# A change to a kernel

A Trainium2 kernel in raw Bass. Each change is traced through the code before it is run; then its result is given, and at the end why.

## The inputs

From the reference program:

~~~python
D_MODEL = 1024
BATCH = 1
SEQ = 1024
DEPTH = 1
CHUNK = 64
N_MIXERS = 2
D_FF = 2816
N_Q_HEADS = 16
N_KV_HEADS = 4
HEAD_DIM = 64
GQA_GROUP = N_Q_HEADS // N_KV_HEADS
Q_DIM = N_Q_HEADS * HEAD_DIM
KV_DIM = N_KV_HEADS * HEAD_DIM
QKV_DIM = Q_DIM + 2 * KV_DIM
WINDOW = 128
WINDOW_CHUNKS = WINDOW // CHUNK
N_PREV_CHUNKS = WINDOW_CHUNKS - 1
KEY_SPAN = WINDOW_CHUNKS * CHUNK
EXPAND = 2
D_INNER = EXPAND * D_MODEL
SSM_HEAD_DIM = 64
SSM_HEADS = D_INNER // SSM_HEAD_DIM
SSM_GROUPS = 8
HEADS_PER_GROUP = SSM_HEADS // SSM_GROUPS
D_STATE = 128
CONV_WIDTH = 4
CONV_DIM = D_INNER + 2 * SSM_GROUPS * D_STATE
IN_PROJ_DIM = D_INNER + CONV_DIM + SSM_HEADS
DT_MIN = 0.001
DT_MAX = 0.1
NORM_EPS = 1e-6
kernel_name = "hybrid_swa_sink_mamba2_macaron"
_drawn_inputs = setup_inputs
def setup_inputs(seed: int = 0) -> dict:
    key = jax.random.key(seed)
    ks = iter(jax.random.split(key, 40))
    n_attn = (DEPTH + N_MIXERS - 1) // N_MIXERS
    n_ssm = (DEPTH + N_MIXERS - 2) // N_MIXERS
    f32 = jnp.float32
    def nrm(shape, fan_in):
        return jax.random.normal(next(ks), shape, f32) * fan_in ** -0.5
    def gain(shape):
        return 1.0 + 0.02 * jax.random.normal(next(ks), shape, f32)
    def small(shape, s=0.01):
        return s * jax.random.normal(next(ks), shape, f32)
    x = jax.random.normal(next(ks), (BATCH, SEQ, D_MODEL), f32)
    u = jax.random.uniform(next(ks), (n_ssm, SSM_HEADS), f32)
    dt0 = jnp.exp(u * (math.log(DT_MAX) - math.log(DT_MIN)) + math.log(DT_MIN))
    dt_bias = dt0 + jnp.log(-jnp.expm1(-dt0))
    a_log = jnp.log(jax.random.uniform(next(ks), (n_ssm, SSM_HEADS), f32, 1.0, 16.0))
    return {
        "x": x,
        "ffn1_norm": gain((DEPTH, D_MODEL)),
        "ffn1_w_gate": nrm((DEPTH, D_MODEL, D_FF), D_MODEL),
        "ffn1_w_up": nrm((DEPTH, D_MODEL, D_FF), D_MODEL),
        "ffn1_w_down": nrm((DEPTH, D_FF, D_MODEL), D_FF),
        "mix_norm": gain((DEPTH, D_MODEL)),
        "ffn2_norm": gain((DEPTH, D_MODEL)),
        "ffn2_w_gate": nrm((DEPTH, D_MODEL, D_FF), D_MODEL),
        "ffn2_w_up": nrm((DEPTH, D_MODEL, D_FF), D_MODEL),
        "ffn2_w_down": nrm((DEPTH, D_FF, D_MODEL), D_FF),
        "attn_w_qkv": nrm((n_attn, D_MODEL, QKV_DIM), D_MODEL),
        "attn_b_qkv": small((n_attn, QKV_DIM)),
        "attn_sinks": small((n_attn, N_Q_HEADS), 0.5),
        "attn_w_o": nrm((n_attn, Q_DIM, D_MODEL), Q_DIM),
        "attn_b_o": small((n_attn, D_MODEL)),
        "ssm_w_in": nrm((n_ssm, D_MODEL, IN_PROJ_DIM), D_MODEL),
        "ssm_conv_w": nrm((n_ssm, CONV_WIDTH, CONV_DIM), CONV_WIDTH),
        "ssm_conv_b": small((n_ssm, CONV_DIM)),
        "ssm_dt_bias": dt_bias,
        "ssm_a_log": a_log,
        "ssm_d": gain((n_ssm, SSM_HEADS)),
        "ssm_norm": gain((n_ssm, D_INNER)),
        "ssm_w_out": nrm((n_ssm, D_INNER, D_MODEL), D_INNER),
        "final_norm": gain((D_MODEL,)),
    }
def setup_inputs(seed=0):
    import zlib
    import numpy as np
    out = dict(_drawn_inputs(seed))
    spreads = {}
    factors = {'ffn1_norm': 6.908,
     'mix_norm': 8.0,
     'ffn2_norm': 21.663,
     'attn_b_qkv': 5.3,
     'attn_sinks': 8.0,
     'attn_b_o': 46.32,
     'final_norm': 8.441}
    for name, (base, spread) in spreads.items():
        noise = np.random.default_rng([zlib.crc32(name.encode()), seed]).standard_normal(out[name].shape)
        drawn = base * np.exp(spread * noise) if base else spread * noise
        out[name] = __import__('jax').numpy.asarray(drawn.astype(out[name].dtype))
    for name, factor in factors.items():
        out[name] = (out[name] * factor).astype(out[name].dtype)
    return out
~~~

## The kernel

This version passes the check below. Parts that the changes do not touch are left out, as marked.

~~~python
from contextlib import ExitStack
import concourse.bass as bass
from concourse import mybir
P = 128
T, D, F = 1024, 1024, 2816
TT, KD = T // P, D // P
HALF = 512
GROUP = 2 * P
GROUPS = F // GROUP
HEADS, KV_HEADS, DH, CHUNK = 16, 4, 64, 64
# ... lines 11 to 16 stand in the diff
QKV_UNITS = 4 + 10
O_UNITS = 32
R_FFN1 = 0
R_QKV = R_FFN1 + GROUPS * DOWN_UNITS
R_O = R_QKV + 2 * QKV_UNITS
R_FFN2 = R_O + 2 * O_UNITS
S_FFN1 = 0
S_QKV = S_FFN1 + 6 * GROUPS
S_O = S_QKV + 24
S_FFN2 = S_O + 16
U_FFN1, U_FFN2 = 0, 4 * GROUPS
N_FFN1, N_MIX, N_FFN2, N_FINAL = 0, TT, 2 * TT, 3 * TT
# ... lines 29 to 37 left out
def qkv_done(n):
    half, j = divmod(n, 12)
    return R_QKV + half * QKV_UNITS + (4 if j < 2 else 4 + j - 1)
# ... lines 41 to 51 stand in the diff
        return nc.alloc_sbuf_tensor_at(name, shape, dt, offset=place[region] + skip)
    x_res = sb("x_res", "x", [P, TT, D])
    hT = sb("hT", "hT", [P, 2, KD, T], F32R)
# ... lines 55 to 58 left out
    stage_d = sb("stage_d", "stage_d", [P, 2, D])
    stage_qkv = sb("stage_qkv", "stage_g", [P, 2, KD, P])
    a_T = sb("a_T", "act", [P, 2, 2, T], F32R)
# ... lines 62 to 68 stand in the diff
    k_T = sb("k_T", "stage_u", [P, 2, T])
    v_at = sb("v_at", "act", [P, 2 * TT, KV_DIM])
    probs = sb("probs", "hn", [P, 4, 4, P])
    probs_T = sb("probs_T", "tmp", [P, 2, 4 * P], skip=4096)
    b_o_row = sb("b_o_row", "tmp", [P, D], skip=4096)
    ident = sb("ident", "rest", [P, P])
    v_bias = sb("v_bias", "rest", [P, KV_DIM], skip=512)
    stat = sb("stat", "rest", [P, 6, 4], skip=1536)
    SS, VAR, RVAR, R0, CORR, RSTD = range(6)
# ... lines 78 to 87 left out
    with ctx:
        def sem(name):
            return ctx.enter_context(nc.semaphore(name))
        def bank(name):
            return ctx.enter_context(nc.psum_tensor(name, [P, HALF], F32))
        banks = [bank(f"bank{n}") for n in range(8)]
        x_loaded = [sem(f"x_loaded{t}") for t in range(TT)]
        norm_w_loaded = sem("norm_w_loaded")
        bias_loaded = sem("bias_loaded")
        gate_up_loaded = sem("gate_up_loaded")
        down_loaded = sem("down_loaded")
# ... lines 99 to 105 stand in the diff
        split_done = sem("split_done")
        gate_up_done = sem("gate_up_done")
        gate_up_free = sem("gate_up_free")
# ... lines 109 to 111 left out
        ring_full = sem("ring_full")
        ring_free = sem("ring_free")
        square_done = sem("square_done")
        var_done = sem("var_done")
        root_done = sem("root_done")
        rstd_done = sem("rstd_done")
        weighted = sem("weighted")
        hn_done = sem("hn_done")
        turned = sem("turned")
# ... lines 121 to 143 left out
        def _(sp):
            def row_of(vector):
                return vector.rearrange("(o n) -> o n", o=1).broadcast_to([P, D])
            def load_norm(vector, norms_before):
                if norms_before:
                    sp.wait_ge(weighted, norms_before)
                sp.dma_start(norm_w[:, :], row_of(vector)).then_inc(norm_w_loaded, 16)
            def load_gate_up(gate, up, column):
                sp.dma_start(stage_g[:, :, :], gate[:, bass.ds(column, GROUP)].rearrange("(k p) c -> p k c", p=P)
                             ).then_inc(gate_up_loaded, 16)
                sp.dma_start(stage_u[:, :, :], up[:, bass.ds(column, GROUP)].rearrange("(k p) c -> p k c", p=P)
                             ).then_inc(gate_up_loaded, 16)
# ... lines 156 to 158 left out
            def load_groups(gate, up, down, s0):
                with sp.Fori(0, GROUPS - 1) as i:
                    sp.wait_ge(split_done, i * 6 + (s0 + 4))
                    load_gate_up(gate, up, i * GROUP + GROUP)
                    sp.wait_ge(split_done, i * 6 + (s0 + 6))
                    load_down(down, i * GROUP + GROUP)
            def load_x(t):
# ... lines 166 to 174 stand in the diff
            bk = b_qkv[HEADS * DH:HEADS * DH + KV_DIM].rearrange("(i p) -> p i", i=2)
            bv = b_qkv[HEADS * DH + KV_DIM:].rearrange("(o n) -> o n", o=1)
            sk = sinks.rearrange("(o i s j e) -> o e i s j", o=1, i=2, s=2, j=2)
            with nc.allow_non_contiguous_dma(reason="a few hundred words of biases and sinks"):
                for s in range(2):
                    for i in range(2):
                        sp.dma_start(q_bias[64 * s:64 * s + 64, i, :], bq[s][:, i, :]).then_inc(bias_loaded, 16)
                    sp.dma_start(sink_raw[64 * s:64 * s + 64, :, :, :],
                                 sk[:, s].broadcast_to([64, 2, 2, 2])).then_inc(bias_loaded, 16)
                sp.dma_start(k_bias[:, :], bk).then_inc(bias_loaded, 16)
            sp.dma_start(v_bias[:, :], bv.broadcast_to([P, KV_DIM])).then_inc(bias_loaded, 16)
            load_groups(ffn1_w_gate, ffn1_w_up, ffn1_w_down, S_FFN1)
            load_norm(mix_norm, N_MIX)
            def load_qkv(n):
                sp.wait_ge(split_done, S_QKV - 2 if n < 2 else S_QKV + n - 1)
# ... lines 190 to 196 left out
            def load_wo(m):
                sp.wait_ge(split_done, S_QKV if m < 2 else S_O + m - 1)
                i, e = divmod(m % 8, 4)
                for s in range(2):
                    sp.dma_start(stage_d[64 * s:64 * s + 64, m % 2, :], wo_view[i, s, e]).then_inc(wo_loaded[m % 2], 16)
# ... lines 202 to 205 left out
            sp.wait_ge(a_ready, U_FFN2)
            sp.dma_start(b_o_row[:, :], row_of(b_o)).then_inc(b_o_loaded, 16)
# ... lines 208 to 212 left out
            sp.wait_ge(scores_done, 32)
            load_gate_up(ffn2_w_gate, ffn2_w_up, 0)
            sp.wait_ge(split_done, S_FFN2)
            load_down(ffn2_w_down, 0)
            load_groups(ffn2_w_gate, ffn2_w_up, ffn2_w_down, S_FFN2)
# ... lines 218 to 226 stand in the diff
            pool.wait_ge(ident_ready, 1)
            pool.affine_select(out=ident[:, :], in_=ident[:, :], compare_op=ALU.not_equal, fill=1.0,
                               base=0, pattern=[[-1, P]], channel_multiplier=1).then_inc(ident_ready, 1)
# ... lines 230 to 240 stand in the diff
            for t in range(TT):
                pool.wait_ge(ring_free, RING + R_QKV - 2 * (TT - 1 - t))
                weigh(N_MIX + t)
            pool.wait_ge(b_o_loaded, 16)
            for t in range(TT):
                pool.wait_ge(square_done, N_MIX + t + 1)
                pool.tensor_tensor(x_res[:, t, :], x_res[:, t, :], b_o_row[:, :], ALU.add).then_inc(b_o_added, 1)
            pool.wait_ge(ring_full, R_QKV)
            pool.memset(v_at[0:64, 0, :], 0.0).then_inc(v_zeroed, 1)
            for b in range(32):
# ... lines 251 to 254 left out
                pool.tensor_tensor(probs[:, b % 4], probs[:, b % 4],
                                   soft_inv[:, b % 4, :].rearrange("p (j o) -> p j o", o=1).broadcast_to([P, 4, P]),
                                   ALU.mult).then_inc(probs_ready, 1)
            pool.wait_ge(probs_turned, 32)
            for t in range(4):
                pool.wait_ge(ring_free, RING + R_O + O_UNITS)
                weigh(N_FFN2 + t)
# ... lines 262 to 270 stand in the diff
                mm = None
                for n, ((w_hi, w_lo), (m_hi, m_lo)) in enumerate(parts):
# ... lines 273 to 283 left out
            def turn(m):
                if m in (N_FFN1, N_MIX):
                    pe.wait_ge(ident_ready, 2) if m == N_FFN1 else pe.wait_ge(gate_up_free, 2 + U_FFN2)
                if m == N_FFN2:
                    pe.wait_ge(o_ready, 32)
                if m >= 1:
                    pe.wait_ge(hT_ready, m)
# ... lines 291 to 304 stand in the diff
                    if n >= 4 - len(pending):
                        turn(pending[n - (4 - len(pending))])
            def gate_up_unit(u0, s0, i, f, half, next_group=0):
                n = i * 4 + (u0 + 4 * next_group + 2 * f + half)
                pe.wait_ge(split_done, i * 6 + (s0 + 6 * next_group + 2 * f + 2))
                pe.wait_ge(gate_up_free, n + 1)
                gate_up(f, half).then_inc(gate_up_done, 1)
            def down_unit(r0, u0, s0, i, t, dh):
                d = 2 * t + dh
                if d == 0:
                    pe.wait_ge(split_done, i * 6 + (s0 + 6))
                if dh == 0 and t % 4 == 0:
                    pe.wait_ge(a_ready, i * 4 + (u0 + 3 + t // 4))
                pe.wait_ge(ring_free, i * DOWN_UNITS + (r0 + d + 1))
                three_passes(banks[4 + (r0 + d) % RING][:, :],
                             [((a_T[:, 0, f, t * P:(t + 1) * P], a_T[:, 1, f, t * P:(t + 1) * P]),
                               (w[:, 4 + f, 0, dh * HALF:(dh + 1) * HALF], w[:, 4 + f, 1, dh * HALF:(dh + 1) * HALF]))
                              for f in range(2)], True, True).then_inc(ring_full, 1)
            def swiglu(r0, u0, s0, m_next):
# ... lines 324 to 332 left out
                gate_up_unit(u0, s0, i, 0, 1)
                gate_up_unit(u0, s0, i, 1, 0)
                gate_up_unit(u0, s0, i, 1, 1)
# ... lines 336 to 343 stand in the diff
            pe.wait_ge(hT_ready, N_FFN1 + TT)
            swiglu(R_FFN1, U_FFN1, S_FFN1, N_MIX)
            def v_unit(half, j):
                r = R_QKV + half * QKV_UNITS + j
                if j == 0:
                    pe.wait_ge(hT_ready, N_MIX + 4 * half + 4)
                    pe.wait_ge(split_done, S_QKV + 12 * half + 2)
                pe.wait_ge(ring_free, r + 1)
                t = 4 * half + j
                slots = slice(QKV_SLOT[0], QKV_SLOT[1] + 1, QKV_SLOT[1] - QKV_SLOT[0])
                three_passes(banks[4 + r % RING][:, 0:KV_DIM],
                             [((hT[:, 0, k, t * P:(t + 1) * P], hT[:, 1, k, t * P:(t + 1) * P]),
                               (w_k[:, slots, 0, k, :], w_k[:, slots, 1, k, :]))
                              for k in range(KD)], True, True).then_inc(ring_full, 1)
# ... lines 358 to 367 left out
            def o_unit(half, n):
                g, rest = divmod(n, 8)
                j, dh = divmod(rest, 2)
                t = 4 * half + j
                r = R_O + half * O_UNITS + n
                if rest == 0:
                    pe.wait_ge(split_done, S_O + 2 * (4 * half + g) + 2)
                pe.wait_ge(o_ready, 16 * half + 8 * (g // 2) + 2 * j + 2)
                pe.wait_ge(ring_free, r + 1)
                three_passes(banks[4 + r % RING][:, :],
                             [((hT[:, 0, 2 * g + f, t * P:(t + 1) * P], hT[:, 1, 2 * g + f, t * P:(t + 1) * P]),
                               (w[:, o_slots(4 * half + g)[f], 0, dh * HALF:(dh + 1) * HALF],
                                w[:, o_slots(4 * half + g)[f], 1, dh * HALF:(dh + 1) * HALF]))
                              for f in range(2)], True, True).then_inc(ring_full, 1)
# ... lines 382 to 401 left out
            def turn_probs(u):
                for s in range(2):
                    b = 2 * u + s
                    pe.wait_ge(probs_ready, b + 1)
                    if b >= 2:
                        pe.wait_ge(o_ready, b - 1)
                    else:
                        pe.wait_ge(hT_ready, N_MIX + TT)
                    for block_ in range(4):
                        mm = pe.transpose(banks[2 + s][:, block_ * P:(block_ + 1) * P], probs[:, b % 4, block_, :], ident[:, :])
                    mm.then_inc(probs_turned, 1)
            def times_v(u):
                half, i, j = u // 8, u % 8 // 4, u % 4
                for s in range(2):
# ... lines 416 to 421 left out
                    for cc in range(2):
                        c = 2 * (4 * half + j) + cc
                        mm = pe.matmul(banks[2 + s][:, cc * 256:(cc + 1) * 256], v_at[:, c, i * P:(i + 1) * P],
                                       probs_T[:, s, cc * 256:(cc + 1) * 256], start=True, stop=True)
# ... lines 426 to 433 stand in the diff
            for j in range(4):
                v_unit(1, j)
            tile = 2
            for u in range(8):
# ... lines 438 to 445 left out
                tile += 1
                if u >= 1:
# ... lines 448 to 473 stand in the diff
        def _(act):
            def hi_of(stage, slot_view):
                act.activation(slot_view, stage, ACT.Copy).then_inc(hi_done, 1)
            def hi_gate_up(f):
                hi_of(stage_g[:, :, f * P:(f + 1) * P], w_k[:, f, 0])
                hi_of(stage_u[:, :, f * P:(f + 1) * P], w_k[:, 2 + f, 0])
# ... lines 480 to 496 stand in the diff
                act.wait_ge(turned, m + 1)
                for q in range(2):
                    act.activation(hT[:, 0, 4 * q:4 * q + 4, t * P:(t + 1) * P],
                                   banks[2 + q][:, :].rearrange("p (k c) -> p k c", k=4), ACT.Copy
                                   ).then_inc(hT_hi_done, 1)
            def hidden(u0, i, f, half):
                n = i * 4 + (u0 + 2 * f + half)
                act.wait_ge(gate_up_done, n + 1)
                act.wait_ge(gate_up_free, n + 1)
                act.activation(silu_g[:, half, :], banks[2 * half][:, :], ACT.Silu).then_inc(silu_done, 1)
                act.wait_ge(gate_up_free, n + 3)
                act.activation(a_T[:, 0, f, half * HALF:(half + 1) * HALF], a_full[:, half, :], ACT.Copy
                               ).then_inc(a_hi_done, 1)
            def swiglu(r0, u0, l0):
                with act.Fori(0, GROUPS - 1) as i:
                    hidden(u0, i, 0, 0)
                    hidden(u0, i, 0, 1)
                    act.wait_ge(gate_up_loaded, i * 32 + 32 * (l0 + 2))
# ... lines 515 to 519 left out
                    act.wait_ge(ring_full, i * DOWN_UNITS + (r0 + DOWN_UNITS))
                    hi_down()
# ... lines 522 to 537 stand in the diff
            swiglu(R_FFN1, U_FFN1, 0)
            loads = [0, 0]
            def hi_qkv(n):
                loads[n % 2] += 32 if QKV_TILES[n % 12][0] == "q" else 16
                act.wait_ge(qkv_loaded[n % 2], loads[n % 2])
                if n < 3:
                    act.wait_ge(ring_full, R_QKV) if n == 2 else act.wait_ge(gate_up_done, U_FFN2)
                else:
                    act.wait_ge(ring_full, qkv_done(n - 3))
                hi_of(stage_qkv[:, n % 2], w_k[:, QKV_SLOT[n % 3], 0])
            for n in range(2):
# ... lines 549 to 560 stand in the diff
                    act.activation(v_at[64:128, 2 * t, :], v_at[0:64, 2 * t + 1, :], ACT.Copy).then_inc(v_shifted, 1)
                    if t < TT - 1:
                        act.activation(v_at[0:64, 2 * t + 2, :], v_at[64:128, 2 * t + 1, :], ACT.Copy
# ... lines 564 to 568 left out
            def exps(u):
                half, i, j = u // 8, u % 8 // 4, u % 4
                for s in range(2):
# ... lines 572 to 575 left out
                    else:
                        act.wait_ge(turned, N_MIX + TT)
# ... lines 578 to 594 left out
            def take_outputs(u):
                half, i, j = u // 8, u % 8 // 4, u % 4
                t = 4 * half + j
                for s in range(2):
                    b = 2 * u + s
                    rows = slice(64 * s, 64 * s + 64)
                    act.wait_ge(pv_done, b + 1)
                    act.activation(
                        hT[rows, 0, 4 * i:4 * i + 4, t * P:(t + 1) * P].rearrange("p e (c q) -> p e c q", c=2),
                        banks[2 + s][rows, :].rearrange("p (c e q) -> p e c q", c=2, e=4), ACT.Copy
                    ).then_inc(o_hi_done, 1)
            def hi_wo(m):
                g = m // 2
                act.wait_ge(wo_loaded[m % 2], 32 * (m // 2 + 1))
                slot = o_slots(g)[m % 2]
                if g == 0:
                    act.wait_ge(ring_full, qkv_done(21 + m))
                elif g == 1:
                    act.wait_ge(scores_done, 16) if slot == 0 else act.wait_ge(ring_full, qkv_done(23))
                elif slot == 4 and g == 5:
                    act.wait_ge(scores_done, 32)
                else:
                    act.wait_ge(ring_full, R_O + 8 * (g - 1))
                hi_of(stage_d[:, m % 2, :], w[:, slot, 0, :])
            hi_qkv(15)
            for u in range(8):
# ... lines 621 to 625 left out
                for n in SPLIT_AHEAD[u]:
# ... lines 627 to 634 stand in the diff
                take_probs(u - 1)
# ... lines 636 to 661 stand in the diff
            act.wait_ge(ring_full, R_FFN2)
            hi_down()
# ... lines 664 to 670 stand in the diff
            def step(ins):
                steps[0] += 1
                ins.then_inc(dve_step, 1)
                dve.wait_ge(dve_step, steps[0])
            def lo_of(n, stage, hi, lo):
                dve.wait_ge(hi_done, n + 1)
                dve.tensor_tensor(lo, stage, hi.bitcast(F32), ALU.subtract).then_inc(split_done, 1)
            def lo_gate_up(n, f):
                lo_of(n, stage_g[:, :, f * P:(f + 1) * P], w_k[:, f, 0], w_k[:, f, 1])
                lo_of(n + 1, stage_u[:, :, f * P:(f + 1) * P], w_k[:, 2 + f, 0], w_k[:, 2 + f, 1])
# ... lines 681 to 701 stand in the diff
                    dve.wait_ge(hT_hi_done, 2 * m + q + 1)
                    ins = dve.tensor_tensor(hT[:, 1, 4 * q:4 * q + 4, t * P:(t + 1) * P],
                                            banks[2 + q][:, :].rearrange("p (k c) -> p k c", k=4),
                                            hT[:, 0, 4 * q:4 * q + 4, t * P:(t + 1) * P].bitcast(F32), ALU.subtract)
                ins.then_inc(hT_ready, 1)
            def hidden(u0, i, f, half):
                n = i * 4 + (u0 + 2 * f + half)
                dve.wait_ge(silu_done, n + 1)
                dve.tensor_tensor(a_full[:, half, :], silu_g[:, half, :], banks[2 * half + 1][:, :], ALU.mult
                                  ).then_inc(gate_up_free, 1)
# ... lines 712 to 715 left out
            def add_to_x(r, bank_, t, dh, factor):
                dve.wait_ge(ring_full, r + 1)
                cols = x_res[:, t, dh * HALF:(dh + 1) * HALF]
                dve.scalar_tensor_tensor(out=cols, in0=banks[4 + bank_][:, :], scalar=factor, in1=cols,
                                         op0=ALU.mult, op1=ALU.add).then_inc(ring_free, 1)
# ... lines 721 to 723 left out
            def swiglu(r0, u0, s0):
                with dve.Fori(0, GROUPS - 1) as i:
# ... lines 726 to 735 left out
                    lo_down(i * 6 + (s0 + 10))
# ... lines 737 to 752 stand in the diff
            for cc in range(2):
                dve.tensor_scalar(neg_sink[:, :, :, 2 * cc:2 * cc + 2], sink_raw[:, :, :, :], -1.0, None, ALU.mult
                                  ).then_inc(sink_ready, 1)
# ... lines 756 to 767 stand in the diff
                dve.wait_ge(ring_full, r + 1)
                src = banks[4 + r % RING][:, :]
# ... lines 770 to 775 left out
                ins.then_inc(ring_free, 1)
            for t in range(TT):
                add_down(R_FFN1, GROUPS - 1, t)
# ... lines 779 to 791 stand in the diff
                take_qk(0, n)
# ... lines 793 to 804 left out
            def inverses(u):
                for s in range(2):
# ... lines 807 to 810 left out
                    dve.reciprocal(soft_inv[:, b % 4, :], soft[:, SUM, b % 4, :]).then_inc(inv_done, 1)
            def take_outputs(u):
                half, i, j = u // 8, u % 8 // 4, u % 4
                t = 4 * half + j
                for s in range(2):
                    b = 2 * u + s
                    rows = slice(64 * s, 64 * s + 64)
                    dve.wait_ge(o_hi_done, b + 1)
                    def heads(v):
                        return hT[rows, v, 4 * i:4 * i + 4, t * P:(t + 1) * P].rearrange("p e (c q) -> p e c q", c=2)
                    dve.tensor_tensor(heads(1), banks[2 + s][rows, :].rearrange("p (c e q) -> p e c q", c=2, e=4),
                                      heads(0).bitcast(F32), ALU.subtract).then_inc(o_ready, 1)
            def lo_wo(m):
                slot = o_slots(m // 2)[m % 2]
                lo_of(S_O + m, stage_d[:, m % 2, :], w[:, slot, 0, :], w[:, slot, 1, :])
# ... lines 826 to 832 stand in the diff
                maxima(u)
                if u >= 2:
                    take_outputs(u - 2)
# ... lines 836 to 839 left out
                for n in SPLIT_AHEAD[u]:
# ... lines 841 to 848 stand in the diff
                take_outputs(u - 2)
# ... lines 850 to 854 left out
                add_o(0, n + 2)
                add_o(0, n + 3)
# ... lines 857 to 891 stand in the diff
    "attn_w_qkv": [D, HEADS * DH + 2 * KV_DIM], "attn_b_qkv": [HEADS * DH + 2 * KV_DIM], "attn_sinks": [HEADS],
    "attn_w_o": [HEADS * DH, D], "attn_b_o": [D], "final_norm": [D],
}
def kernel(**inputs):
# ... lines 896 to 902 stand in the diff
        args.append(nc.dram_tensor(f"in_{name}", shape, F32, kind="ExternalInput").ap())
    args.append(nc.dram_tensor("out_dram", [T, D], F32, kind="ExternalOutput").ap())
# ... lines 905 to 907 left out
~~~

## The check

Each version is built for the chip and then run in the instruction-level simulator with its race detector on. The run must end, and the outputs must be finite and agree with the reference within bounds. A version can fail by a data race, a semaphore race, a deadlock, NaN or inf, wrong values, a read of memory that it has not written, or a refusal by the build. The simulator fills memory that was never written with NaN and refuses most reads of bytes that still belong to an earlier tile.

## Change 1, to the kernel above

~~~diff
--- before.py
+++ after.py
@@ -11,6 +11,7 @@
 KV_DIM = KV_HEADS * DH
 EPS = 1e-6
 RING = 4
+TURN_LAG = 3
 F32, F32R = mybir.dt.float32, mybir.dt.float32r
 ALU, ACT, AX = mybir.AluOpType, mybir.ActivationFunctionType, mybir.AxisListType
 DOWN_UNITS = 2 * TT
@@ -41,11 +42,11 @@
 def trunk(nc, x, ffn1_norm, ffn1_w_gate, ffn1_w_up, ffn1_w_down, mix_norm, ffn2_norm,
           ffn2_w_gate, ffn2_w_up, ffn2_w_down, w_qkv, b_qkv, sinks, w_o, b_o, final_norm, out):
     ctx = ExitStack()
-    base = 16512
+    base = -(-nc.sbuf_base // 64) * 64
     place = {}
     at = base
     for name, size in (("x", 32), ("hT", 64), ("w", 48), ("stage_g", 8), ("stage_u", 8),
-                       ("stage_d", 8), ("act", 16), ("tmp", 8), ("hn", 8), ("norm_w", 4), ("rest", 2)):
+                       ("stage_d", 8), ("act", 16), ("tmp", 8), ("hn", 16), ("norm_w", 4), ("rest", 2)):
         place[name] = at
         at += size * 1024
     def sb(name, region, shape, dt=F32, skip=0):
@@ -62,7 +63,7 @@
     silu_g = sb("silu_g", "tmp", [P, 2, HALF])
     a_full = sb("a_full", "tmp", [P, 2, HALF], skip=4096)
     junk = sb("junk", "tmp", [P, D])
-    hn = sb("hn", "hn", [P, 2, D])
+    hn = sb("hn", "hn", [P, 4, D])
     norm_w = sb("norm_w", "norm_w", [P, D])
     q_T = {key: sb(f"q_T{key[0]}{key[1]}", "w", [P, HALF // CHUNK, 4, CHUNK], skip=slot * 8192)
            for key, slot in Q_SLOT.items()}
@@ -99,7 +100,7 @@
         qkv_loaded = [sem(f"qkv_loaded{s}") for s in range(2)]
         wo_loaded = [sem(f"wo_loaded{s}") for s in range(2)]
         b_o_loaded = sem("b_o_loaded")
-        stored = [sem(f"stored{s}") for s in range(2)]
+        stored = [sem(f"stored{s}") for s in range(4)]
         ident_ready = sem("ident_ready")
         sink_ready = sem("sink_ready")
         hi_done = sem("hi_done")
@@ -166,9 +167,10 @@
                 sp.dma_start(x_res[:, t, :], x[t * P:(t + 1) * P, :]).then_inc(x_loaded[t], 16)
             load_x(0)
             load_norm(ffn1_norm, 0)
-            load_x(1)
+            for t in range(1, 3):
+                load_x(t)
             load_gate_up(ffn1_w_gate, ffn1_w_up, 0)
-            for t in range(2, TT):
+            for t in range(3, TT):
                 load_x(t)
             load_down(ffn1_w_down, 0)
             bq = b_qkv[0:HEADS * DH].rearrange("(i s e p) -> s p i e", i=2, s=2, e=4)
@@ -218,9 +220,9 @@
             load_norm(final_norm, N_FINAL)
             for t in range(TT):
                 sp.wait_ge(hn_done, N_FINAL + t + 1)
-                sp.dma_start(out[t * P:(t + 1) * P, :], hn[:, t % 2, :]).then_inc(stored[t % 2], 16)
-            for s in range(2):
-                sp.wait_ge(stored[s], 16 * TT // 2)
+                sp.dma_start(out[t * P:(t + 1) * P, :], hn[:, t % 4, :]).then_inc(stored[t % 4], 16)
+            for s in range(4):
+                sp.wait_ge(stored[s], 16 * TT // 4)
         @block.gpsimd
         def _(pool):
             pool.memset(ident[:, :], 0.0).then_inc(ident_ready, 1)
@@ -230,11 +232,9 @@
             def weigh(m):
                 t = m % TT
                 pool.wait_ge(norm_w_loaded, 16 * (m // TT + 1))
-                if m >= N_FINAL + 2:
-                    pool.wait_ge(stored[m % 2], 16 * ((m - N_FINAL) // 2))
-                elif m >= 2:
-                    pool.wait_ge(turned, m - 1)
-                pool.tensor_tensor(hn[:, m % 2, :], x_res[:, t, :], norm_w[:, :], ALU.mult).then_inc(weighted, 1)
+                if m >= 4:
+                    pool.wait_ge(turned, m - 3)
+                pool.tensor_tensor(hn[:, m % 4, :], x_res[:, t, :], norm_w[:, :], ALU.mult).then_inc(weighted, 1)
             for t in range(TT):
                 pool.wait_ge(x_loaded[t], 16)
                 weigh(N_FFN1 + t)
@@ -262,9 +262,6 @@
             for t in range(4, TT):
                 pool.wait_ge(ring_free, RING + R_FFN2 - 2 * (TT - 1 - t))
                 weigh(N_FFN2 + t)
-            for t in range(TT):
-                pool.wait_ge(ring_free, RING + R_FFN2 + GROUPS * DOWN_UNITS - 2 * (TT - 1 - t))
-                weigh(N_FINAL + t)
         @block.tensor
         def _(pe):
             def three_passes(psum, parts, first, last):
@@ -291,14 +288,15 @@
                 pe.wait_ge(hn_done, m + 1)
                 for k in range(KD):
                     mm = pe.transpose(banks[2 + k // 4][:, (k % 4) * P:(k % 4 + 1) * P],
-                                      hn[:, m % 2, k * P:(k + 1) * P], ident[:, :])
+                                      hn[:, m % 4, k * P:(k + 1) * P], ident[:, :])
                 mm.then_inc(turned, 1)
             def first_gate_up(u0, s0, m0, pending):
                 pe.wait_ge(hT_ready, m0 + 4)
-                pe.wait_ge(split_done, s0 + 2)
                 pe.wait_ge(gate_up_free, u0 + 1)
                 pieces = [(bank_, slot, ks) for bank_, slot in ((0, 0), (1, 2)) for ks in ((0, 4), (4, 8))]
                 for n, (bank_, slot, (k0, k1)) in enumerate(pieces):
+                    if k0 == 0:
+                        pe.wait_ge(split_done, s0 + 1 + n // 2)
                     mm = three_passes(banks[bank_][:, :], columns(slot, 0, range(k0, k1)), k0 == 0, k1 == KD)
                     if n == 3:
                         mm.then_inc(gate_up_done, 1)
@@ -336,8 +334,8 @@
                 for t in range(TT):
                     for dh in range(2):
                         down_unit(r0, u0, s0, i, t, dh)
-                    if m_next is not None and t >= 2:
-                        turn(m_next + t - 2)
+                    if m_next is not None and t >= TURN_LAG:
+                        turn(m_next + t - TURN_LAG)
             for t in range(4):
                 turn(N_FFN1 + t)
             first_gate_up(U_FFN1, S_FFN1, N_FFN1, [N_FFN1 + t for t in range(4, TT)])
@@ -426,8 +424,8 @@
                     mm.then_inc(pv_done, 1)
             for j in range(4):
                 v_unit(0, j)
-                if j in (1, 3):
-                    turn(N_MIX + 6 + j // 2)
+                if j < TURN_LAG:
+                    turn(N_MIX + TT - TURN_LAG + j)
             for j in range(2, 12):
                 qk_unit(0, j)
             pe.wait_ge(hT_ready, N_MIX + TT)
@@ -448,26 +446,24 @@
                     times_v(u - 1)
             for u in range(8, 16):
                 scores(u)
-                o_unit(0, 4 * (u - 8)) if u > 8 else None
-                o_unit(0, 4 * (u - 8) + 1) if u > 8 else None
+                o_unit(0, 4 * (u - 8))
+                o_unit(0, 4 * (u - 8) + 1)
                 turn_probs(u - 1)
-                if u == 8:
-                    o_unit(0, 0)
-                    o_unit(0, 1)
                 o_unit(0, 4 * (u - 8) + 2)
                 o_unit(0, 4 * (u - 8) + 3)
                 times_v(u - 1)
-            turn_probs(15)
             for n in range(4):
                 o_unit(1, n)
+            turn_probs(15)
+            for n in range(4, 8):
+                o_unit(1, n)
             times_v(15)
-            for n in range(4, 32):
+            for n in range(8, 32):
                 o_unit(1, n)
-                if n in (11, 15, 19, 23):
-                    turn(N_FFN2 + (n - 11) // 4)
-                if n in (29, 31):
-                    turn(N_FFN2 + 4 + (n - 29) // 2)
-            first_gate_up(U_FFN2, S_FFN2, N_FFN2, [N_FFN2 + 6, N_FFN2 + 7])
+                if n in (15, 18, 21, 24):
+                    turn(N_FFN2 + (n - 15) // 3)
+            turn(N_FFN2 + 4)
+            first_gate_up(U_FFN2, S_FFN2, N_FFN2, [N_FFN2 + t for t in range(5, TT)])
             pe.wait_ge(hT_ready, N_FFN2 + TT)
             swiglu(R_FFN2, U_FFN2, S_FFN2, None)
         @block.scalar
@@ -480,17 +476,21 @@
             def hi_down():
                 for f in range(2):
                     hi_of(stage_d[:, f, :], w[:, 4 + f, 0, :])
-            def norm_front(m):
+            def square(m):
                 if m >= 4:
                     act.wait_ge(rstd_done, m - 3)
+                if m >= 1:
+                    act.wait_ge(square_done, m)
                 act.activation(junk[:, :], x_res[:, m % TT, :], ACT.Square,
                                accum_out=stat[:, SS, m % 4:m % 4 + 1]).then_inc(square_done, 1)
-                act.wait_ge(var_done, m + 1)
-                act.activation(stat[:, R0, m % 4:m % 4 + 1], stat[:, RVAR, m % 4:m % 4 + 1],
-                               ACT.Sqrt).then_inc(root_done, 1)
+            def root(m, tiles=1):
+                act.wait_ge(var_done, m + tiles)
+                act.activation(stat[:, R0, m % 4:m % 4 + tiles], stat[:, RVAR, m % 4:m % 4 + tiles],
+                               ACT.Sqrt).then_inc(root_done, tiles)
+            def scale(m):
                 act.wait_ge(rstd_done, m + 1)
                 act.wait_ge(weighted, m + 1)
-                act.activation(hn[:, m % 2, :], hn[:, m % 2, :], ACT.Copy,
+                act.activation(hn[:, m % 4, :], hn[:, m % 4, :], ACT.Copy,
                                scale=stat[:, RSTD, m % 4:m % 4 + 1]).then_inc(hn_done, 1)
             def norm_back(m):
                 t = m % TT
@@ -522,16 +522,20 @@
                 for f in range(2):
                     for half in range(2):
                         hidden(u0, GROUPS - 1, f, half)
+            act.wait_ge(ring_free, RING)
+            act.activation(stat[:, R0, 0:1], stat[:, RSTD, 0:1], ACT.Sqrt)
             for t in range(TT):
                 act.wait_ge(x_loaded[t], 16)
-                norm_front(N_FFN1 + t)
-                if t >= 1:
-                    norm_back(N_FFN1 + t - 1)
+                square(N_FFN1 + t)
+                if t >= 2:
+                    norm_back(N_FFN1 + t - 2)
+                root(N_FFN1 + t)
                 if t == 2:
                     act.wait_ge(gate_up_loaded, 32)
                     hi_gate_up(0)
                 if t == 6:
                     hi_gate_up(1)
+            norm_back(N_FFN1 + TT - 2)
             norm_back(N_FFN1 + TT - 1)
             act.wait_ge(down_loaded, 16)
             hi_down()
@@ -549,12 +553,16 @@
                 hi_qkv(n)
             for t in range(TT):
                 act.wait_ge(ring_free, RING + R_QKV - 2 * (TT - 1 - t))
-                norm_front(N_MIX + t)
-                if t >= 2:
-                    norm_back(N_MIX + t - 2)
+                square(N_MIX + t)
+                if t >= 1:
+                    scale(N_MIX + t - 1)
+                if t >= TURN_LAG:
+                    norm_back(N_MIX + t - TURN_LAG)
+                root(N_MIX + t)
+            scale(N_MIX + TT - 1)
             hi_qkv(2)
-            norm_back(N_MIX + 6)
-            norm_back(N_MIX + 7)
+            for t in range(TT - TURN_LAG, TT):
+                norm_back(N_MIX + t)
             def shift_v(half):
                 for t in range(4 * half, 4 * half + 4):
                     act.wait_ge(ring_free, RING + R_QKV + half * QKV_UNITS + t % 4 + 1)
@@ -627,8 +635,9 @@
                     hi_qkv(n)
                 if u == 0:
                     shift_v(1)
-            hi_wo(0)
-            hi_wo(1)
+                if u == 7:
+                    hi_wo(0)
+                    hi_wo(1)
             for u in range(8, 16):
                 take_outputs(u - 2)
                 exps(u)
@@ -636,26 +645,38 @@
                 hi_wo(u - 6)
             take_outputs(14)
             take_probs(15)
-            take_outputs(15)
             hi_wo(10)
             hi_wo(11)
+            act.wait_ge(ring_free, RING + R_O + O_UNITS)
             for t in range(4):
-                act.wait_ge(ring_free, RING + R_O + O_UNITS)
-                norm_front(N_FFN2 + t)
-                if t >= 1:
-                    norm_back(N_FFN2 + t - 1)
-                hi_wo(12 + t)
+                square(N_FFN2 + t)
+            root(N_FFN2, 4)
+            take_outputs(15)
+            scale(N_FFN2)
+            scale(N_FFN2 + 1)
+            hi_wo(12)
+            hi_wo(13)
+            norm_back(N_FFN2)
+            scale(N_FFN2 + 2)
+            norm_back(N_FFN2 + 1)
+            scale(N_FFN2 + 3)
+            hi_wo(14)
+            hi_wo(15)
+            act.wait_ge(gate_up_loaded, 32 * (GROUPS + 1))
+            norm_back(N_FFN2 + 2)
+            hi_gate_up(0)
             norm_back(N_FFN2 + 3)
-            act.wait_ge(gate_up_loaded, 32 * (GROUPS + 1))
-            hi_gate_up(0)
             for t in range(4, TT):
                 act.wait_ge(ring_free, RING + R_FFN2 - 2 * (TT - 1 - t))
-                norm_front(N_FFN2 + t)
-                if t == 4:
-                    act.wait_ge(ring_full, R_O + 8 * 7)
-                    hi_gate_up(1)
-                if t >= 6:
-                    norm_back(N_FFN2 + t - 2)
+                square(N_FFN2 + t)
+                if t > 4:
+                    scale(N_FFN2 + t - 1)
+                root(N_FFN2 + t)
+            scale(N_FFN2 + TT - 1)
+            norm_back(N_FFN2 + 4)
+            norm_back(N_FFN2 + 5)
+            act.wait_ge(ring_full, R_O + 8 * 7)
+            hi_gate_up(1)
             norm_back(N_FFN2 + 6)
             norm_back(N_FFN2 + 7)
             act.wait_ge(down_loaded, 16 * (GROUPS + 1))
@@ -664,7 +685,8 @@
             swiglu(R_FFN2, U_FFN2, GROUPS)
             for t in range(TT):
                 act.wait_ge(ring_free, RING + R_FFN2 + GROUPS * DOWN_UNITS - 2 * (TT - 1 - t))
-                norm_front(N_FINAL + t)
+                square(N_FINAL + t)
+                root(N_FINAL + t)
         @block.vector
         def _(dve):
             steps = [0]
@@ -681,21 +703,35 @@
             def lo_down(n):
                 for f in range(2):
                     lo_of(n + f, stage_d[:, f, :], w[:, 4 + f, 0, :], w[:, 4 + f, 1, :])
-            def variance(m):
-                c = slice(m % 4, m % 4 + 1)
-                dve.wait_ge(square_done, m + 1)
+            def variance(m, tiles=1):
+                c = slice(m % 4, m % 4 + tiles)
+                dve.wait_ge(square_done, m + tiles)
                 step(dve.tensor_scalar(stat[:, VAR, c], stat[:, SS, c], 1.0 / D, EPS, ALU.mult, ALU.add))
-                dve.reciprocal(stat[:, RVAR, c], stat[:, VAR, c]).then_inc(var_done, 1)
-            def rstd(m):
-                c = slice(m % 4, m % 4 + 1)
-                dve.wait_ge(root_done, m + 1)
-                step(dve.scalar_tensor_tensor(out=stat[:, CORR, c], in0=stat[:, R0, c], scalar=stat[:, R0, c],
-                                              in1=stat[:, VAR, c], op0=ALU.mult, op1=ALU.mult))
+                dve.reciprocal(stat[:, RVAR, c], stat[:, VAR, c]).then_inc(var_done, tiles)
+            def rstd(m, tiles=1):
+                c = slice(m % 4, m % 4 + tiles)
+                dve.wait_ge(root_done, m + tiles)
+                if tiles == 1:
+                    step(dve.scalar_tensor_tensor(out=stat[:, CORR, c], in0=stat[:, R0, c], scalar=stat[:, R0, c],
+                                                  in1=stat[:, VAR, c], op0=ALU.mult, op1=ALU.mult))
+                else:
+                    step(dve.tensor_tensor(stat[:, CORR, c], stat[:, R0, c], stat[:, R0, c], ALU.mult))
+                    step(dve.tensor_tensor(stat[:, CORR, c], stat[:, CORR, c], stat[:, VAR, c], ALU.mult))
                 step(dve.tensor_scalar(stat[:, CORR, c], stat[:, CORR, c], -0.5, 1.5, ALU.mult, ALU.add))
-                dve.tensor_tensor(stat[:, RSTD, c], stat[:, R0, c], stat[:, CORR, c], ALU.mult).then_inc(rstd_done, 1)
-            def norm_front(m):
-                variance(m)
-                rstd(m)
+                dve.tensor_tensor(stat[:, RSTD, c], stat[:, R0, c], stat[:, CORR, c], ALU.mult).then_inc(rstd_done, tiles)
+            def scale(m):
+                dve.wait_ge(rstd_done, m + 1)
+                dve.wait_ge(weighted, m + 1)
+                dve.tensor_scalar(hn[:, m % 4, :], hn[:, m % 4, :], stat[:, RSTD, m % 4:m % 4 + 1], None,
+                                  ALU.mult).then_inc(hn_done, 1)
+            def finish(m):
+                t = m % TT
+                dve.wait_ge(rstd_done, m + 1)
+                dve.wait_ge(norm_w_loaded, 16 * (m // TT + 1))
+                if t >= 4:
+                    dve.wait_ge(stored[m % 4], 16 * (t // 4))
+                dve.scalar_tensor_tensor(out=hn[:, m % 4, :], in0=x_res[:, t, :], scalar=stat[:, RSTD, m % 4:m % 4 + 1],
+                                         in1=norm_w[:, :], op0=ALU.mult, op1=ALU.mult).then_inc(hn_done, 1)
             def norm_back(m):
                 t = m % TT
                 for q in range(2):
@@ -737,16 +773,22 @@
                 for f in range(2):
                     for half in range(2):
                         hidden(u0, GROUPS - 1, f, half)
-            dve.memset(stat[:, RSTD, 0:1], 0.0).then_inc(ring_free, RING)
-            dve.memset(stat[:, RSTD, 1:2], 0.0).then_inc(gate_up_free, 2)
+            dve.memset(stat[:, RSTD, 0:1], 1.0).then_inc(ring_free, RING)
+            dve.memset(stat[:, RSTD, 1:2], 1.0).then_inc(gate_up_free, 2)
             for t in range(TT):
-                norm_front(N_FFN1 + t)
                 if t >= 1:
-                    norm_back(N_FFN1 + t - 1)
+                    rstd(N_FFN1 + t - 1)
+                    scale(N_FFN1 + t - 1)
+                variance(N_FFN1 + t)
+                if t >= 2:
+                    norm_back(N_FFN1 + t - 2)
                 if t == 2:
                     lo_gate_up(S_FFN1, 0)
                 if t == 6:
                     lo_gate_up(S_FFN1 + 2, 1)
+            rstd(N_FFN1 + TT - 1)
+            scale(N_FFN1 + TT - 1)
+            norm_back(N_FFN1 + TT - 2)
             norm_back(N_FFN1 + TT - 1)
             lo_down(S_FFN1 + 4)
             dve.wait_ge(bias_loaded, 8 * 16)
@@ -756,12 +798,11 @@
             swiglu(R_FFN1, U_FFN1, S_FFN1)
             def lo_qkv(n):
                 lo_of(S_QKV + n, stage_qkv[:, n % 2], w_k[:, QKV_SLOT[n % 3], 0], w_k[:, QKV_SLOT[n % 3], 1])
-            def take_v(half):
-                for j in range(4):
-                    r = R_QKV + half * QKV_UNITS + j
-                    dve.wait_ge(ring_full, r + 1)
-                    dve.tensor_tensor(v_at[:, 2 * (4 * half + j) + 1, :], banks[4 + r % RING][:, 0:KV_DIM],
-                                      v_bias[:, :], ALU.add).then_inc(ring_free, 1)
+            def take_v(half, j):
+                r = R_QKV + half * QKV_UNITS + j
+                dve.wait_ge(ring_full, r + 1)
+                dve.tensor_tensor(v_at[:, 2 * (4 * half + j) + 1, :], banks[4 + r % RING][:, 0:KV_DIM],
+                                  v_bias[:, :], ALU.add).then_inc(ring_free, 1)
             def take_qk(half, j):
                 r = R_QKV + half * QKV_UNITS + j + 2
                 kind, i, e = QKV_TILES[j]
@@ -779,13 +820,17 @@
                 if t == 0:
                     lo_qkv(0)
                     lo_qkv(1)
-                norm_front(N_MIX + t)
-                if t >= 2:
-                    norm_back(N_MIX + t - 2)
+                if t >= 1:
+                    rstd(N_MIX + t - 1)
+                if t >= TURN_LAG:
+                    norm_back(N_MIX + t - TURN_LAG)
+                variance(N_MIX + t)
+            rstd(N_MIX + TT - 1)
             lo_qkv(2)
-            norm_back(N_MIX + 6)
-            norm_back(N_MIX + 7)
-            take_v(0)
+            for j in range(4):
+                take_v(0, j)
+                if j < TURN_LAG:
+                    norm_back(N_MIX + TT - TURN_LAG + j)
             lo_qkv(3)
             for n in range(2, 12):
                 lo_qkv(n + 2)
@@ -826,7 +871,8 @@
             def add_o(half, n):
                 r = R_O + half * O_UNITS + n
                 add_to_x(r, r % RING, 4 * half + n % 8 // 2, n % 2, 1.0)
-            take_v(1)
+            for j in range(4):
+                take_v(1, j)
             lo_qkv(15)
             tile = 2
             for u in range(8):
@@ -841,8 +887,9 @@
                     lo_qkv(n)
                 take_qk(1, tile)
                 tile += 1
-            lo_wo(0)
-            lo_wo(1)
+                if u == 7:
+                    lo_wo(0)
+                    lo_wo(1)
             dve.wait_ge(b_o_added, TT)
             for u in range(8, 16):
                 maxima(u)
@@ -857,35 +904,51 @@
             take_outputs(14)
             for n in range(4):
                 add_o(1, n)
-            take_outputs(15)
             lo_wo(10)
             lo_wo(11)
             for n in range(4, 8):
                 add_o(1, n)
-            for t in range(4):
-                norm_front(N_FFN2 + t)
-                if t >= 1:
-                    norm_back(N_FFN2 + t - 1)
-                lo_wo(12 + t)
-                for n in range(8 + 4 * t, 12 + 4 * t):
+            variance(N_FFN2, 4)
+            add_o(1, 8)
+            take_outputs(15)
+            rstd(N_FFN2, 4)
+            for n in range(9, 32):
+                if n >= 24 and n % 2 == 0:
                     add_o(1, n)
-            norm_back(N_FFN2 + 3)
-            lo_gate_up(S_FFN2, 0)
-            for t in range(4, TT):
-                add_o(1, 24 + 2 * (t - 4))
-                add_o(1, 25 + 2 * (t - 4))
-                norm_front(N_FFN2 + t)
-                if t == 4:
-                    lo_gate_up(S_FFN2 + 2, 1)
-                if t >= 6:
-                    norm_back(N_FFN2 + t - 2)
+                    continue
+                add_o(1, n)
+                if n in (12, 13):
+                    lo_wo(n)
+                if n in (16, 19):
+                    norm_back(N_FFN2 + (n - 16) // 3)
+                if n in (20, 21):
+                    lo_wo(n - 6)
+                if n == 22:
+                    norm_back(N_FFN2 + 2)
+                if n == 23:
+                    lo_gate_up(S_FFN2, 0)
+                if n >= 24:
+                    if n == 25:
+                        norm_back(N_FFN2 + 3)
+                    if n > 25:
+                        rstd(N_FFN2 + n // 2 - 9)
+                    variance(N_FFN2 + n // 2 - 8)
+            rstd(N_FFN2 + TT - 1)
+            norm_back(N_FFN2 + 4)
+            norm_back(N_FFN2 + 5)
+            lo_gate_up(S_FFN2 + 2, 1)
             norm_back(N_FFN2 + 6)
             norm_back(N_FFN2 + 7)
             lo_down(S_FFN2 + 4)
             swiglu(R_FFN2, U_FFN2, S_FFN2)
             for t in range(TT):
                 add_down(R_FFN2, GROUPS - 1, t)
-                norm_front(N_FINAL + t)
+                if t >= 1:
+                    rstd(N_FINAL + t - 1)
+                    finish(N_FINAL + t - 1)
+                variance(N_FINAL + t)
+            rstd(N_FINAL + TT - 1)
+            finish(N_FINAL + TT - 1)
 _SHAPES = {
     "x": [T, D], "ffn1_norm": [D], "ffn1_w_gate": [D, F], "ffn1_w_up": [D, F], "ffn1_w_down": [F, D],
     "mix_norm": [D], "ffn2_norm": [D], "ffn2_w_gate": [D, F], "ffn2_w_up": [D, F], "ffn2_w_down": [F, D],
@@ -896,7 +959,8 @@
     import numpy as np
     import concourse.bacc as bacc
     from concourse.bass_utils import run_bass_kernel_spmd
-    nc = bacc.Bacc("TRN2", target_bir_lowering=False, num_devices=1)
+    nc = bacc.Bacc("TRN2", target_bir_lowering=False, num_devices=1,
+                   dynamic_dma_scratch_size=8192)
     arrays, args = {}, []
     for name, shape in _SHAPES.items():
         arrays[f"in_{name}"] = np.ascontiguousarray(inputs[name]).reshape(shape)
~~~

### Trace

1. Hunks in order.
- `TURN_LAG = 3`. `base` comes from `nc.sbuf_base`; region `hn` goes from 8 to 16 KiB, `hn` to 4 slots, `stored` to 4 semaphores.
- SP loads x tile 2 earlier; stores index `t % 4`.
- Pool: `weigh` waits `turned, m - 3`; the final weighs go.
- PE: `first_gate_up` waits at pieces n=0 and n=2; turns lag 3; o_units, `turn_probs(15)` and `times_v(15)` are reordered; the FFN2 turns move.
- ACT: `norm_front` becomes `square`/`root`/`scale`, with a first dummy Sqrt.
- DVE: `variance`/`rstd` take `tiles`; `scale` and `finish` are new; `take_v` is per tile; the FFN2 tail is rewritten.
- Build: DMA scratch becomes 8192.

2. Space. Regions are 32+64+48+8+8+8+16+8+16+4+2 = 214 KiB = 219136 bytes. The old base 16512 is 16384+128; with 8192 of scratch it should be 8320, already a multiple of 64. The listed regions end at 227456, below 229376 and equal to their old end (206 KiB + 16512). `probs` is 8 KiB inside `hn`. No Pool DMA is printed, so smaller scratch starves nothing shown.

3. Dummy Sqrt. It reads RSTD[0], which the memset wrote before `ring_free` reached 4. It writes R0[0]; `root(0)` rewrites that after `square(0)`, then DVE, then `var_done` 1. The Trainium skill calls ACT's queue strict FIFO, and the `var_done` chain passes through a later ACT instruction's completion. DVE's `rstd(0)` overwrites RSTD[0] only after `root_done` 1. Ordered.

4. FFN1 pipeline. ACT: square0, root0, square1, root1, square2, back0, root2. DVE: var0; rstd0, scale0, var1; rstd1, scale1, var2, back0. `back(0)` needs `turned` 1, from `hn_done` 1, from DVE `scale(0)`. root2 needs var2, which precedes DVE's back0. Does slot reuse close? `weigh(4)` waits `turned` 1, and slot 0's reader is turn 0. `square(4)` waits `rstd_done` 1, releasing SS[0]. At t=6 DVE `scale(5)` needs `weighted` 6, so `turned` 2: available. `back(4)` needs turn 4, issued in `first_gate_up` after `hT_ready` 4, which back3 gave at t=5. Piece waits: n=0 needs s0+1 (gate lo), n=2 needs s0+2 (up lo), in the order of `lo_gate_up`.

5. In-place scale and scalar hazard. DVE `scale` waits `rstd_done, m + 1` and `weighted, m + 1`; so do ACT's scales. The skill warns that a same-engine statistic read is stale without a semaphore; that wait supplies one. Multi-step `rstd` uses `step` between dependents.

6. MIX. PE issues turn(8+t-3) after down tile t, for 8..12, then 13, 14, 15 after v_units 0, 1, 2. ACT at t: square(t), scale(t-1), back(t-3), root(t). DVE: add, rstd(t-1), back(t-3), var(t). At t=3, turn 8 needs `hn_done` 9, given by ACT at t=1. Last: `weigh(15)` needs `turned` 12, turn 11, after down tile 6. v_unit(0,0) needs `hT_ready` 12, given by back(11) at t=6. DVE alternates take_v(0,j) with back(13+j), matching PE's v, turn, v, turn, v, turn, v. No cycle. RSTD: `rstd(m+4)` waits a root that ACT issued after scale(m).

7. `hi_wo(0)`/`hi_wo(1)` and their lo halves at `u == 7` stand at the loop's end, the same program order as before. At u=8, o_unit(0,0) needs split S_O+2, `o_ready` 2 and ring space; none depends on `turn_probs(7)`.

8. Attention tail. PE: o(1,0..3), turn_probs(15), o(1,4..7), times_v(15), o(1,8..). o(1,3) needs 32 half-0 adds, done in DVE's loop. ACT: take_probs(15), hi_wo 10 and 11, squares 16..19, root of 4. DVE: adds 0..3, lo_wo 10 and 11, adds 4..7, `variance(16, 4)`. Could root starve `take_outputs(15)`? Variance needs o(1,7), which needs split S_O+10 and adds 0..3, all earlier. add_o(1,8) needs o(1,8), after times_v(15), whose `probs_T` take_probs(15) wrote before the squares; split S_O+12 is there. `junk` covers tmp bytes 0..4095; `probs_T` starts at 4096. Slice 16%4=0 to 4 fits, and increments of 4 bring var, root and rstd to 20.

9. FFN2 tiles 0..3. turn 16 after n=15 needs `o_ready` 32 (take_outputs(15)) and `hn_done` 17. DVE lo_wo 12 and 13 follow adds 12 and 13, before o(1,16) needs S_O+14. back16 at add 16 precedes turn 17 at n=18; back17 at add 19 precedes turn 18 at n=21; lo_wo 14 and 15 at adds 20 and 21 serve o(1,24); back18 at add 22 precedes turn 19 at n=24. These write hT tiles 0..3, no longer read by half-1 o_units.

10. Does the earlier `hi_gate_up(0)` overwrite live weights? It now follows only `turned` 19 (n=21), so o(1,22) and o(1,23) of group 6 may be unread; it writes slots 0 and 2. `o_slots` is left out. The printed waits fit group 6 in slots 1 and 3: `hi_gate_up(1)` waits `R_O + 8 * 7`, exactly group 6's end; slot 0 is a group 1 slot; slot 4 enters at group 5; and `hi_down` (4, 5) waits R_FFN2. Nothing printed puts group 6 in 0 or 2. q_T readers are finished by `scores_done` 32, which SP's stage load waits on. No fault shown, though not proved.

11. Tiles 4..7. DVE n=25: back19, var20; n=27: rstd20, var21; n=29: rstd21, var22; n=31: rstd22, var23; then rstd23. ACT square(20) waits ring_free R_FFN2-6, given by add 25. `weigh(23)` needs `turned` 20. turn 20 follows o(1,31), so hT tiles 4..7 are free; turns 21..23 come after pieces 1..3, with DVE backs 20 and 21 before `lo_gate_up`. No cycle.

12. Final. The removed weighs carried the norm_w, stored and ring_free waits. `finish` has `norm_w_loaded` 64 and `stored[m%4]` 16 for t≥4. Slots 0..3 were read by turns 20..23, ordered by back(23) on DVE. x_res tile t's add precedes through square and root. `hn_done` reaches 25 first by `finish(24)`; its incrementing engine changes only across such chains. SP's waits of 32 on each of four match two stores each.

13. Every chain traced ends, counts agree, and no missing order was found. The riskiest new access is the earlier write of weight slots 0 and 2; the printed line that speaks for group 6 being in other slots is `act.wait_ge(ring_full, R_O + 8 * 7)`, standing before slots 1 and 3 only. The forecast is a pass.

Verdict before the run: it passes the check (chance of passing: 86 in 100).

### Result

The version passed the check.

## Why change 1 passed

A near version deadlocked:

~~~text
DeadlockException: Deadlock detected!
simulate(): machine quiescent with 29 timeline(s) still parked — deadlock:
  core 0 I-3148: parked on SemWait { wait: SyncWait { sync_type: semaphore, id: 138, ant_name: Some("hT_ready"), wait_mode: sem_ge_imm, wait_value: Some(21), wait_reg: None }, receive_overhead_ns: 12 }
  core 0 I-4703: parked on SemWait { wait: SyncWait { sync_type: semaphore, id: 134, ant_name: Some("weighted"), wait_mode: sem_ge_imm, wait_value: Some(24), wait_reg: None }, receive_overhead_ns: 8 }
[cut]
~~~

From that version to this one (the hunks that bear on the fault; 13 others are left out):

~~~diff
--- before.py
+++ after.py
@@ -43,9 +43,9 @@
           ffn2_w_gate, ffn2_w_up, ffn2_w_down, w_qkv, b_qkv, sinks, w_o, b_o, final_norm, out):
     ctx = ExitStack()
-    base = 16512
+    base = -(-nc.sbuf_base // 64) * 64
     place = {}
     at = base
     for name, size in (("x", 32), ("hT", 64), ("w", 48), ("stage_g", 8), ("stage_u", 8),
-                       ("stage_d", 8), ("act", 16), ("tmp", 8), ("hn", 8), ("norm_w", 4), ("rest", 2)):
+                       ("stage_d", 8), ("act", 16), ("tmp", 8), ("hn", 16), ("norm_w", 4), ("rest", 2)):
         place[name] = at
         at += size * 1024
@@ -64,5 +64,5 @@
     a_full = sb("a_full", "tmp", [P, 2, HALF], skip=4096)
     junk = sb("junk", "tmp", [P, D])
-    hn = sb("hn", "hn", [P, 2, D])
+    hn = sb("hn", "hn", [P, 4, D])
     norm_w = sb("norm_w", "norm_w", [P, D])
     q_T = {key: sb(f"q_T{key[0]}{key[1]}", "w", [P, HALF // CHUNK, 4, CHUNK], skip=slot * 8192)
@@ -233,7 +233,7 @@
                 t = m % TT
                 pool.wait_ge(norm_w_loaded, 16 * (m // TT + 1))
-                if m >= 2:
-                    pool.wait_ge(turned, m - 1)
-                pool.tensor_tensor(hn[:, m % 2, :], x_res[:, t, :], norm_w[:, :], ALU.mult).then_inc(weighted, 1)
+                if m >= 4:
+                    pool.wait_ge(turned, m - 3)
+                pool.tensor_tensor(hn[:, m % 4, :], x_res[:, t, :], norm_w[:, :], ALU.mult).then_inc(weighted, 1)
             for t in range(TT):
                 pool.wait_ge(x_loaded[t], 16)
@@ -289,5 +289,5 @@
                 for k in range(KD):
                     mm = pe.transpose(banks[2 + k // 4][:, (k % 4) * P:(k % 4 + 1) * P],
-                                      hn[:, m % 2, k * P:(k + 1) * P], ident[:, :])
+                                      hn[:, m % 4, k * P:(k + 1) * P], ident[:, :])
                 mm.then_inc(turned, 1)
             def first_gate_up(u0, s0, m0, pending):
@@ -671,6 +670,8 @@
                 act.wait_ge(ring_free, RING + R_FFN2 - 2 * (TT - 1 - t))
                 square(N_FFN2 + t)
+                if t > 4:
+                    scale(N_FFN2 + t - 1)
                 root(N_FFN2 + t)
-                scale(N_FFN2 + t)
+            scale(N_FFN2 + TT - 1)
             norm_back(N_FFN2 + 4)
             norm_back(N_FFN2 + 5)
~~~

The tightest place is the last four tiles before FFN2. ACT issues `scale(N_FFN2 + TT - 1)`, tile 23, before `norm_back(N_FFN2 + 4)`, tile 20. That scale waits for `weighted` 24, so Pool must finish `weigh(23)` before any of ACT's backs 20 to 23 is issued.

Here `weigh(23)` waits by `pool.wait_ge(turned, m - 3)` for `turned` 20, which is turn 19. PE issues it after o_unit(1, 24), and its own waits are `hn_done` 20, from ACT's scale 19 ahead of the loop of tiles 4 to 7, and `hT_ready` 19. DVE gives `hT_ready` 19 with back 18 at add 22, and ACT's back 18 stands before the loop of tiles 4 to 7. Four slots of `hn` make that wait sufficient: slot 3 was last read by turn 19.

The near version had two slots and `pool.wait_ge(turned, m - 1)`. `weigh(23)` then needed `turned` 22, so turn 21. Turn 21 waits for `hT_ready` 21, so back 20, which ACT issues only after scale 23. The message shows both ends: parked on `hT_ready` 21 and on `weighted` 24. Moving the scale by one trip does not cut this cycle, because scale 23 precedes back 20 in both versions.

The rule comes from the code: a queue cannot pass its own wait, so slot reuse must not depend on work queued behind it.

On a chip. No chip run of this version is shown, and a pass in the simulator leaves that open.

The trace in hindsight. The forecast was right. Step 11 decided it: "`weigh(23)` needs `turned` 20". It did not spell out that ACT's scale 23 stands before back 20, the order that makes this count critical.

Step 11 is false where it says "ACT square(20) waits ring_free R_FFN2-6": the line adds `RING`, so the value is R_FFN2 - 2. Add 25 does supply it, since 4 + R_O + 32 + 26 is R_FFN2 - 2.

Step 10 rested on the left-out `o_slots`, and step 13 named that place as the riskiest access; its quoted wait precedes only slots 1 and 3. The pass settles that doubt for the simulator.

To carry over. When scales are issued ahead of the backs of earlier tiles on one queue, take the last tile and follow its slot-reuse wait through the turn and the back. The number of slots must cover how far the scales run ahead.
